# A change to a kernel

A Trainium2 kernel in raw Bass. Each change is traced through the code before it is run; then its result is given, and at the end why.

## The inputs

From the reference program:

~~~python
D_MODEL = 1024
BATCH = 1
SEQ = 128
DEPTH = 4
DEC_BATCH = 1
DEC_SEQ = 128
PAST_LEN = 128
GRID_W = 64
N_MIXERS = 3
N_DN = (DEPTH + 2) // 3
N_SC = (DEPTH + 1) // 3
N_NA = DEPTH // 3
N_DENSE = (DEPTH + 1) // 2
N_MOE = DEPTH // 2
DN_DK = 128
DN_DV = 128
DN_HEADS = D_MODEL // DN_DK
DN_CONV = 3
DN_CHUNK = 64
SC_CONV = 3
NA_HD = 64
NA_HEADS = D_MODEL // NA_HD
WIN_H = 8
WIN_W = 16
NA_QB = WIN_W
NA_KB = 2 * WIN_W
D_FF = 2816
N_EXPERTS = 8
TOP_K = 2
D_FF_EXPERT = 1408
EPS = 1e-6
NEG_INF = -1e30
kernel_name = "hybrid_diffusion_trunk_step"
~~~

The reference program's inputs, by name, type and shape:

~~~text
x_prompt: float32 [1, 128, 1024]
x_sample: float32 [1, 128, 1024]
state_dn: float32 [1, 2, 2, 8, 128, 128]
cache_na_k: float32 [1, 1, 16, 128, 64]
cache_na_v: float32 [1, 1, 16, 128, 64]
c: float32 [1, 1024]
c_ctx: float32 [1024]
ada_w: float32 [4, 1024, 6144]
ada_b: float32 [4, 6144]
norm_mix: float32 [4, 1024]
norm_ffn: float32 [4, 1024]
dn_w_in: float32 [2, 1024, 4096]
dn_w_ab: float32 [2, 1024, 32]
dn_conv: float32 [2, 3, 3072]
dn_a_log: float32 [2, 2, 8]
dn_dt_bias: float32 [2, 2, 8]
dn_norm: float32 [2, 128]
dn_w_out: float32 [2, 1024, 1024]
sc_w_in: float32 [1, 1024, 3072]
sc_conv: float32 [1, 3, 1024]
sc_w_out: float32 [1, 1024, 1024]
na_w_qkv: float32 [1, 1024, 3072]
na_q_norm: float32 [1, 64]
na_k_norm: float32 [1, 64]
na_rpb: float32 [1, 16, 15, 31]
na_w_out: float32 [1, 1024, 1024]
ff_w_gu: float32 [2, 1024, 5632]
ff_w_down: float32 [2, 2816, 1024]
moe_router: float32 [2, 1024, 8]
moe_w_gu: float32 [2, 8, 1024, 2816]
moe_w_down: float32 [2, 8, 1408, 1024]
~~~

## The kernel

This version passes the check below. Parts that the changes do not touch are left out, as marked.

~~~python
from contextlib import ExitStack
import numpy as np
import concourse.bass as bass
from concourse import mybir
ALU = mybir.AluOpType
ACT = mybir.ActivationFunctionType
AX = mybir.AxisListType
F32 = mybir.dt.float32
P = 128
DM = 1024
KC = DM // P
T = 128
NT = 2 * T
DEPTH = 4
H = 8
# ... lines 16 to 22 stand in the diff
SLOTS = 11
SLOT = 3072
SCR = 3
LEV = 6
KIND = ["dn", "sc", "na", "dn"]
C_ID, C_ONE, C_TF, C_TB, C_BLK, C_NAM, C_LEV = 0, 128, 256, 384, 512, 640, 768
C_RK = C_LEV + LEV * 2 * P
NCONST = C_RK + NE * NE
def shape_constants():
# ... lines 32 to 42 left out
    for l in range(LEV):
        b = 1 << l
        m = ((i // (2 * b)) == (j // (2 * b))) & ((i // b) % 2 == 1) & ((j // b) % 2 == 0)
        c[:, C_LEV + 2 * l * P:C_LEV + (2 * l + 1) * P] = m
# ... lines 47 to 56 stand in the diff
            for _ in range(n):
                while ptr in held:
                    ptr = (ptr + 1) % SLOTS
                landed[ptr] += 16 * dmas
                self.slot.append(ptr)
                self.before.append(holder[ptr])
                self.arrived.append(landed[ptr])
# ... lines 64 to 70 stand in the diff
                self.scratch[l] = s0
# ... lines 72 to 80 stand in the diff
                k += 1
# ... lines 82 to 91 left out
PLAN = Plan()
DN_LAYERS = [l for l in range(DEPTH) if KIND[l] == "dn"]
def trunk(nc, a, outs):
    y_p, y_s, new_dn, new_k, new_v = outs
    with ExitStack() as ctx:
        def sb(name, shape):
            return ctx.enter_context(nc.sbuf_tensor(name, shape, F32))
        def sem(name):
            return ctx.enter_context(nc.semaphore(name))
        ring = sb("ring", [P, SLOTS, SLOT])
# ... lines 102 to 113 stand in the diff
        arow = sb("arow", [P, 32])
        sm = sb("sm", [P, 24, 32])
        ps = ctx.enter_context(nc.psum_tensor("ps", [P, 8, 512], F32))
        rpad = nc.dram_tensor("rpb_rows", (NH * 3, GRID_W * 127), F32, kind="Internal").ap()
        ident = cst[:, C_ID:C_ID + P]
        ones = cst[:, C_ONE:C_ONE + P]
# ... lines 120 to 126 left out
        def wk(off, *dims):
            n = int(np.prod(dims))
            assert off + n <= 10240
            v = work[:, off:off + n]
            if len(dims) == 1:
                return v
            names = "abcd"[:len(dims)]
            return v.rearrange("p (%s) -> p %s" % (" ".join(names), " ".join(names)),
                               **dict(zip(names, dims)))
        def scratch(l, off, *dims):
            s0 = PLAN.scratch[l]
            v = ring[:, s0:s0 + SCR, :].rearrange("p s n -> p (s n)")[:, off:off + int(np.prod(dims))]
            assert off + int(np.prod(dims)) <= SCR * SLOT
            if len(dims) == 1:
                return v
            names = "abcd"[:len(dims)]
            return v.rearrange("p (%s) -> p %s" % (" ".join(names), " ".join(names)),
                               **dict(zip(names, dims)))
        mixT = wk(0, KC, NT)
        W1, W2, W3, W4 = 2048, 4096, 6144, 8192
        xtok = wk(0, 2, DM)
# ... lines 148 to 154 stand in the diff
        y_e = wk(5120, DM)
        G_sel, G_cmb = wk(6144, 2, P), wk(6400, 2, P)
# ... lines 157 to 165 left out
        qT, kT, zT = wk(W1, KC, NT), wk(W2, KC, NT), wk(W3, KC, NT)
        vtok = wk(W4, H, 2, P)
# ... lines 168 to 176 stand in the diff
        state_out = [sem("state_out0"), sem("state_out1")]
        kv_out, y_out = sem("kv_out"), sem("y_out")
        unit_done = sem("unit_done")
        p_pro, p_ss, p_gu, p_ab, p_at = (sem("p_" + n) for n in ("pro", "ss", "gu", "ab", "at"))
        d_ae, d_ar = sem("d_ae"), sem("d_ar")
        p_l2, p_vt, p_kt, p_ct, p_fin = (sem("p_" + n) for n in ("l2", "vt", "kt", "ct", "fin"))
# ... lines 183 to 190 stand in the diff
            sem("d_" + n) for n in ("dec", "qd", "m", "u", "r0", "y", "z", "v"))
        d_loc, d_max, d_p, d_pt = (sem("d_" + n) for n in ("loc", "max", "p", "pt"))
        a_chain, a_pro, a_sq, a_rs, a_h, a_pj, a_sl, a_silu, a_l2sq, a_l2n, a_l2r, a_gate = (
            sem("a_" + n) for n in ("chain", "pro", "sq", "rs", "h", "pj", "sl", "silu", "l2sq", "l2n", "l2r", "gate"))
        a_dec, a_qe, a_t, a_o = (sem("a_" + n) for n in ("dec", "qe", "t", "o"))
        a_cp, a_exp, a_pt, a_mix = (sem("a_" + n) for n in ("cp", "exp", "pt", "mix"))
        o_z = sem("o_z")
        moe_in = [sem(f"moe_in{x}") for x in range(SLOTS)]
        moe = {n: sem(f"m_{n}") for n in
             ("p_gu", "p_tr", "p_down", "p_sc", "p_st", "p_ga", "p_ht", "p_rt",
# ... lines 201 to 207 stand in the diff
        VT0, KT0 = {0: 0, 2: 4, 3: 8}, {0: 0, 2: 2, 3: 4}
        MIX0 = {0: 0, 1: 4, 3: 8}
# ... lines 210 to 220 stand in the diff
            n = int(np.prod(dims))
            v = sm[:, i, 0:n]
            if len(dims) == 1:
                return v
            names = "abcd"[:len(dims)]
            return v.rearrange("p (%s) -> p %s" % (" ".join(names), " ".join(names)),
                               **dict(zip(names, dims)))
        DTB, EXPA, U_, BCP, MAX0, AU, EX, LN1, EB, G_, B1, BETA, GC, TG, EG, KD, NEG_EG, BKD = range(18)
        LG, CMB, MX4, GQ, SEL, MX = range(18, 24)
# ... lines 230 to 234 left out
        def S0(l): return scratch(l, 5120, 2, H, P)
        def STG(l, p): return scratch(l, 7168 + 256 * p, 2, P)
# ... lines 237 to 242 stand in the diff
        def RS(l, b): return scratch(l, (8192 if KIND[l] == "na" else 3584) + 512 * b, 512)
        def SS(p): return scratch(2, 4096 + 768 * p, 2, 384)
# ... lines 245 to 251 left out
        def _(sp):
# ... lines 253 to 255 left out
            done = [0]
            def slot_free(n):
                if PLAN.before[n] is None:
                    return
                free(*PLAN.before[n])
            def free(kind, m):
# ... lines 262 to 268 left out
                else:
                    sp.wait_ge(d_mix, 4 if m == 0 else 12)
                    for out in state_out:
                        sp.wait_ge(out, 64 if m == 0 else 128)
            def panel(n, w, n0, width):
                slot_free(n)
# ... lines 275 to 280 stand in the diff
                sp.dma_start(g, gate).then_inc(landed, 16)
                sp.dma_start(v, up).then_inc(landed, 16)
# ... lines 283 to 298 stand in the diff
                    c = it * DFE + j * P
                    ffn_unit(PLAN.slot[n0 + j], slot_in[PLAN.slot[n0 + j]],
# ... lines 301 to 303 left out
                def expert(it, j):
                    gu, dn = a["moe_w_gu"][l // 2], a["moe_w_down"][l // 2]
# ... lines 306 to 336 left out
        def _(po):
            def rows(k, r0, src):
                po.dma_start(prow[r0:r0 + src.shape[0], k, 0:src.shape[1]], src).then_inc(par_in, 16)
# ... lines 340 to 347 left out
            for j in range(3):
                rows(5, 8 * j, a["sc_conv"][0, j].rearrange("(n p) -> n p", p=P))
# ... lines 350 to 357 stand in the diff
                    .then_inc(small_in, 16)
# ... lines 359 to 407 left out
        def _(pe):
            def mm(out, lhsT, rhs, start=True, stop=True, **kw):
                return pe.matmul(out, lhsT, rhs, start=start, stop=stop, **kw)
            def arrive(n):
                pe.wait_ge(slot_in[PLAN.slot[n]], PLAN.arrived[n])
            pe.wait_ge(consts_in, 16)
            pe.wait_ge(x_in, 32)
            for b in range(4):
                for k in range(2):
                    for g in range(2):
                        c = 2 * b + k
# ... lines 419 to 456 stand in the diff
                    ins = mm(ps[:, 7, 0:NT], ones, hT[:, k, :], k == 0, k == KC - 1)
                ins.then_inc(p_ss, 1)
            def project(n, b, rhs, s=None):
                arrive(n)
                w = ring[:, PLAN.slot[n], 0:KC * 256].rearrange("p (k n) -> p k n", k=KC)
                for c in range(2):
                    for k in range(KC):
                        if s is not None and c == 0:
                            pe.wait_ge(d_h, 8 * s + k + 1)
                            pe.wait_ge(a_h, 8 * s + k + 1)
                        ins = mm(ps[:, b, c * NT:(c + 1) * NT], w[:, k, c * P:(c + 1) * P], rhs[:, k, :],
# ... lines 468 to 477 stand in the diff
                    pe.wait_ge(a_l2n, L20[l] + w - 1)
                mm(ps[:, src_bank, :], mat, SQ(l, w % 2)).then_inc(p_l2, 1)
            def deltanet(l):
                i = DN_LAYERS.index(l)
                u = PLAN.first[l]["in"]
# ... lines 483 to 489 stand in the diff
                        mm(ps[:, 6, 32 * g:32 * g + 32], hT[:, k, g * P:(g + 1) * P], wab[:, k, :],
                           k == 0, k == KC - 1)
                mm(ps[:, 6, 64:96], ones[0:1, :], arow[0:1, :]).then_inc(p_ab, 1)
                pe.wait_ge(a_sl, SL0[l] + 12)
                for m in range(4):
                    if m >= 2:
                        pe.wait_ge(d_vt, VT0[l] + m - 1)
                    for c in range(4):
                        h, g = 2 * m + c // 2, c % 2
# ... lines 499 to 506 stand in the diff
                    for c in range(4):
                        ins = pe.transpose(ps[:, 4 + m, c * P:(c + 1) * P], kT[:, 4 * m + c, 0:P], ident)
# ... lines 509 to 537 left out
                    def f(h, p, hd, X, Y, Z):
                        if lev == 0:
                            pe.wait_ge(d_qd, hd + 1)
                            pe.wait_ge(a_qe, hd + 1)
                        else:
                            pe.wait_ge(d_u, nth(hd, lev - 1))
                        for c, d, g in combos():
                            ins = pe.transpose(cols(X, c), UU(l, p)[:, c, :], ident)
                        ins.then_inc(p_t, 1)
                    return f
                def s_m(lev):
                    def f(h, p, hd, X, Y, Z):
                        pe.wait_ge(a_t, nth(hd, lev - 1))
                        for c, d, g in combos():
                            ins = mm(cols(X, c), AT(l, p)[:, c, :], TT(l, p)[:, c, :])
                        ins.then_inc(p_m, 1)
                    return f
                def s_mu(lev):
                    def f(h, p, hd, X, Y, Z):
                        pe.wait_ge(d_m, nth(hd, lev - 1))
                        for c, d, g in combos():
                            ins = mm(cols(Y, c), MM(l, p)[:, c, :], UU(l, p)[:, c, :])
                        ins.then_inc(p_mu, 1)
# ... lines 561 to 590 left out
                steps = [s_kk, s_t(0)]
                for lev in range(1, LEV):
# ... lines 593 to 601 stand in the diff
            def shortconv(l):
                u = PLAN.first[l]["in"]
                for n in range(12):
                    j, part = n // 3, n % 3
                    if n >= 2:
                        m = n - 2
                        if m % 3 == 2:
# ... lines 609 to 622 stand in the diff
                        ins = pe.transpose(ps[:, 6 + m, c * P:(c + 1) * P],
                                           kctok[:, (4 * m + c) * P:(4 * m + c + 1) * P], ident)
                    ins.then_inc(p_ct, 1)
                pe.wait_ge(a_pj, PJ0[l] + 12)
                for m in range(4):
                    if m >= 2:
                        pe.wait_ge(d_vt, VT0[l] + m - 1)
                    for c in range(4):
                        ch, g = 4 * (m % 2) + c, m // 2
# ... lines 632 to 639 stand in the diff
                    for c in range(4):
                        ins = pe.transpose(ps[:, 4 + m, c * P:(c + 1) * P], kT[:, 4 * m + c, 0:P], ident)
# ... lines 642 to 647 stand in the diff
                        pe.wait_ge(d_loc, j - 1)
# ... lines 649 to 683 left out
            done = [0]
# ... lines 685 to 799 left out
            def ffn(l):
# ... lines 801 to 827 left out
                with pe.Fori(1, revs) as it:
                    gate_up(it, 0, False)
                    down(it - 1, SLOTS - 1)
                    for j in range(1, SLOTS):
                        gate_up(it, j, False)
# ... lines 833 to 840 stand in the diff
                (experts if l % 2 else ffn)(l)
            pe.wait_ge(d_x, 8 * DEPTH)
# ... lines 843 to 848 left out
        def _(act):
            chained = [0]
            def link(ins):
                chained[0] += 1
                ins.then_inc(a_chain, 1)
# ... lines 854 to 867 stand in the diff
                f(rstd[:], rstd[:], ACT.Exp, scale=-0.5).then_inc(a_rs, 1)
# ... lines 869 to 876 stand in the diff
                n = len(srcs)
                for w in range(0, n + 2, 2):
# ... lines 879 to 884 left out
                    if w >= 2:
# ... lines 886 to 892 left out
                        for v in both:
                            act.wait_ge(a_l2n, L20[l] + v + 1)
                            f(RS(l, v % 2), RS(l, v % 2), ACT.Exp, scale=-0.5).then_inc(a_l2r, 1)
            def deltanet(l):
                i = DN_LAYERS.index(l)
                u = PLAN.first[l]["in"]
                dest = [pair(t, w) for t in (qT, kT, mixT) for w in range(4)]
# ... lines 900 to 906 stand in the diff
                            f(CB(l, w % 2).rearrange("p c g n -> p (c g) n")[:, :, 1:129], ps4(w % 2),
                              ACT.Copy).then_inc(a_pj, 1)
                        else:
                            f(pair(zT, w - 12), ps[:, w % 2, :], ACT.Silu).then_inc(a_pj, 1)
# ... lines 911 to 944 left out
                steps = [s_qe, s_dec] + [s_t(x) for x in range(LEV - 1)] + [s_o]
# ... lines 946 to 949 left out
                groups(l, [pair(mixT, m) for m in range(4)], 8, 1.0 / P,
                       lambda w: act.wait_ge(a_o, H * (i + 1)) if w == 0 else None)
            def shortconv(l):
                u = PLAN.first[l]["in"]
                for j in range(4):
# ... lines 955 to 968 stand in the diff
                def soft(j):
# ... lines 970 to 976 left out
                def expo(j):
                    p = j % 2
                    act.wait_ge(d_max, j + 1)
                    for hh in range(2):
                        for m, (x, y) in enumerate(((0, 2 * P), (2 * P, 3 * P))):
                            ins = f(SS(p)[:, hh, x:y], SS(p)[:, hh, x:y], ACT.Exp,
                                    bias=sv(MX4, 32)[:, 8 * p + 2 * m + hh:8 * p + 2 * m + hh + 1],
# ... lines 984 to 997 left out
            done = [0]
# ... lines 999 to 1062 left out
        def _(dve):
            chained = [0]
            def link(ins):
                chained[0] += 1
                ins.then_inc(d_chain, 1)
# ... lines 1068 to 1125 stand in the diff
                for tap, first in ((1, True), (0, False), (2, False)):
# ... lines 1127 to 1135 left out
            def deltanet(l):
# ... lines 1137 to 1159 left out
                for m in range(4):
                    dve.wait_ge(p_vt, VT0[l] + m + 1)
                    cp(vtok[:, 2 * m:2 * m + 2].rearrange("p h g n -> p (h g n)"), ps[:, 4 + m % 2, :]).then_inc(d_vt, 1)
                for w in range(8):
# ... lines 1164 to 1169 stand in the diff
                for g in range(2):
                    stt(sv(G_, 2, 2, H)[:, :, g, :], sv(B1, 2, 2, H)[:, :, g, :], -1.0, expa, ALU.mult, ALU.mult)
                link(ts(sv(EB, 32), sv(EB, 32), 1.0, None, ALU.add))
                dve.reciprocal(sv(BETA, 32), sv(EB, 32)).then_inc(d_gate, 1)
# ... lines 1174 to 1182 left out
                def col(k, d, g, h):
# ... lines 1184 to 1217 left out
                    def f(h, p, hd, X, Y, Z):
                        dve.wait_ge(p_m, nth(hd, lev - 1))
                        halves(ps4(X), level(lev), MM(l, p), ALU.mult).then_inc(d_m, 1)
                    return f
                def s_u(lev):
                    def f(h, p, hd, X, Y, Z):
                        dve.wait_ge(p_mu, nth(hd, lev - 1))
                        tt(UU(l, p), UU(l, p), ps4(Y), ALU.subtract).then_inc(d_u, 1)
# ... lines 1226 to 1245 left out
                steps = [s_dec, s_qd]
# ... lines 1247 to 1256 stand in the diff
                    ins = stt(t, t, par[:, 4 + l, 72:73], RS(l, m % 2), ALU.mult, ALU.mult)
                    ins.then_inc(d_l2, 1)
                    dve.wait_ge(d_l2, L20[l] + 8 + m + 1)
                    tt(t, t, pair(zT, m), ALU.mult).then_inc(d_mix, 1)
            def shortconv(l):
# ... lines 1262 to 1265 left out
                link(ins)
# ... lines 1267 to 1273 stand in the diff
                    dve.wait_ge(d_prod, j + 1)
# ... lines 1275 to 1277 left out
                    tt(mixT[:, 2 * j:2 * j + 2, :], sc_y[:, b], sc_b[:, b], ALU.mult).then_inc(d_mix, 1)
# ... lines 1279 to 1284 stand in the diff
                for m in range(4):
                    dve.wait_ge(p_vt, VT0[l] + m + 1)
                    cp(na_vtok[:, m // 2, 512 * (m % 2):512 * (m % 2) + 512], ps[:, 4 + m % 2, :]).then_inc(d_vt, 1)
                link(ts(sv(GQ, 2)[:, 1:2], par[:, 6, 0:1], sv(GQ, 2)[:, 0:1], None, ALU.mult))
                for w in range(8):
                    t = pair(qT if w < 4 else kT, w % 4)
# ... lines 1291 to 1296 stand in the diff
                def local(j):
# ... lines 1298 to 1325 left out
            done = [0]
# ... lines 1327 to 1369 left out
            def experts(l):
# ... lines 1371 to 1429 left out
                for b in range(4):
# ... lines 1431 to 1437 stand in the diff
                c0, revs = FFN0[l], DFF // DFE
# ... lines 1439 to 1446 left out
                with dve.Fori(1, revs) as it:
                    for j in range(SLOTS):
# ... lines 1449 to 1457 stand in the diff
                norm(2 * l + 1)
# ... lines 1459 to 1480 left out
~~~

## The check

Each version is built for the chip and then run in the instruction-level simulator with its race detector on. The run must end, and the outputs must be finite and agree with the reference within bounds. A version can fail by a data race, a semaphore race, a deadlock, NaN or inf, wrong values, a read of memory that it has not written, or a refusal by the build. The simulator fills memory that was never written with NaN and refuses most reads of bytes that still belong to an earlier tile.

## Change 1, to the kernel above

~~~diff
--- before.py
+++ after.py
@@ -16,7 +16,7 @@
 NH = 16
 HD = 64
 DFF, DFE, NE, TOP_K = 2816, 1408, 8, 2
-N_PAR = 12 + 8 + 3 + 4 + 2
+N_PAR = 12 + 8 + 3 + 4
 GRID_W, WIN_H, WIN_W = 64, 8, 16
 EPS = 1e-6
 NEG = -1e30
@@ -47,10 +47,29 @@
         c[:, C_LEV + (2 * l + 1) * P:C_LEV + (2 * l + 2) * P] = m.T
     c[:, C_RK:] = (np.arange(NE)[:, None] > np.arange(NE)[None, :]).reshape(-1)
     return c
+N_IN = {"dn": 16, "sc": 12, "na": 12}
+ADA_K, ADA_T = KC, 3
+ADA_N = ADA_K * ADA_T
+EARLY, GATES, CORE, NA_IN, NA_GATES = 8, 16, 48, 8, 16
+def sequence(l):
+    ada = [("ada", x) for x in range(ADA_N * DEPTH)]
+    units = [("in", i) for i in range(N_IN[KIND[l]])]
+    if l == 0:
+        units = ada[:EARLY] + units + ada[EARLY:EARLY + GATES + CORE]
+    if KIND[l] == "na":
+        late = ada[EARLY + GATES + CORE:]
+        mixed = []
+        for i, u in enumerate(units):
+            mixed.append(u)
+            if 1 <= i <= NA_IN:
+                mixed.append(late[i - 1])
+        units = mixed + late[NA_IN:]
+    return units + [("out", i) for i in range(4)]
 class Plan:
     def __init__(self):
         self.first, self.slot, self.before, self.arrived = [], [], [], []
         self.scratch, self.scratch_before, self.moe_slot, self.moe_before = {}, {}, {}, {}
+        self.ada = {}
         holder, landed, ptr, held, k = [None] * SLOTS, [0] * SLOTS, 0, [], 0
         def add(n, dmas):
             nonlocal ptr
@@ -64,7 +83,7 @@
                 holder[ptr] = ("unit", len(self.slot) - 1)
                 ptr = (ptr + 1) % SLOTS
         for l in range(DEPTH):
-            f = {}
+            f = {"in": {}, "out": {}}
             if KIND[l] != "sc":
                 s0 = ptr if ptr + SCR <= SLOTS else 0
                 held = list(range(s0, s0 + SCR))
@@ -72,9 +91,9 @@
                 kinds = [holder[x] for x in held if holder[x]]
                 self.scratch_before[l] = ("moe" if any(k == "moe" for k, _ in kinds) else
                                           max([m for _, m in kinds], default=None))
-            for name, n, d in (("ada", 16, 1), ("in", {"dn": 16, "sc": 12, "na": 12}[KIND[l]], 1), ("out", 4, 1)):
-                f[name] = len(self.slot)
-                add(n, d)
+            for name, i in sequence(l):
+                (self.ada if name == "ada" else f[name])[i] = len(self.slot)
+                add(1, 1)
             if KIND[l] != "sc":
                 for s in held:
                     holder[s] = ("scratch", k)
@@ -102,12 +121,11 @@
         xT = sb("xT", [P, KC, NT])
         hT = sb("hT", [P, KC, NT])
         cst = sb("cst", [P, NCONST])
-        par = sb("par", [P, 9, P])
-        mod = sb("mod", [P, 6 * KC, 2])
-        gsc = sb("gsc", [P, 2, KC, 2])
+        par = sb("par", [P, 8, P])
+        mods = sb("mods", [P, DEPTH, 6 * KC, 2])
+        gscs = sb("gscs", [P, DEPTH, 2, KC, 2])
         csil = sb("csil", [P, 2, KC])
         eps = sb("eps", [P, 1])
-        rstd = sb("rstd", [P, NT])
         work = sb("work", [P, 10240])
         wab = sb("wab", [P, KC, 32])
         rout = sb("rout", [P, KC, NE])
@@ -148,7 +166,7 @@
         prow = wk(2048, 9, P)
         gate_s = wk(W1, 3, NT)
         act_s = wk(W1 + 768, 3, NT)
-        ada_rows = wk(W2, 2, 384)
+        rstd = wk(W1 + 1536, NT)
         h_tok = wk(0, 2, DM)
         xg = wk(2048, KC, P)
         y_sum = wk(3072, KC, NT)
@@ -168,9 +186,9 @@
         ktok = hT[:, 0:4, :].rearrange("p a b -> p (a b)").rearrange("p (h n) -> p h n", h=H)
         na_bias = wk(W3, NH, P)
         na_vtok = wk(W4, 2, DM)
-        rpb_sb = wk(W4, 127)
+        rpb_sb = wk(W4 + 512, 127)
         slot_in = [sem(f"slot_in{i}") for i in range(SLOTS)]
-        consts_in, x_in, par_in = sem("consts_in"), sem("x_in"), sem("par_in")
+        consts_in, x_in, par_in, c_in = sem("consts_in"), sem("x_in"), sem("par_in"), sem("c_in")
         small_in = sem("small_in")
         s0_in, ctx_in, rpb_in, rpb_rows, bias_in = (sem("s0_in"), sem("ctx_in"), sem("rpb_in"),
                                                     sem("rpb_rows"), sem("bias_in"))
@@ -183,8 +201,8 @@
         p_kk, p_m, p_mu, p_t, p_y, p_z, p_tz, p_o = (
             sem("p_" + n) for n in ("kk", "m", "mu", "t", "y", "z", "tz", "o"))
         p_s, p_pt, p_av = sem("p_s"), sem("p_pt"), sem("p_av")
-        d_chain, d_pro, d_mod, d_x, d_h, d_prod, d_act, d_mix, d_conv, d_l2, d_vt, d_kt, d_ct = (
-            sem("d_" + n) for n in ("chain", "pro", "mod", "x", "h", "prod", "act", "mix", "conv", "l2",
+        d_chain, d_pro, d_x, d_h, d_prod, d_act, d_mix, d_conv, d_l2, d_vt, d_kt, d_ct = (
+            sem("d_" + n) for n in ("chain", "pro", "x", "h", "prod", "act", "mix", "conv", "l2",
                                     "vt", "kt", "ct"))
         d_gate, d_fin = sem("d_gate"), sem("d_fin")
         d_dec, d_qd, d_m, d_u, d_r0, d_y, d_z, d_v = (
@@ -201,7 +219,7 @@
               "a_silu", "a_at", "a_y", "a_s", "a_xg", "a_ht", "a_lg",
               "d_act", "d_y", "d_sc", "d_gc", "d_g", "d_xg", "d_ht", "d_sel", "d_np", "d_lg")}
         ctx.enter_context(nc.allow_non_contiguous_dma("weight panels and small parameters"))
-        IN_UNITS = {"dn": 16, "sc": 12, "na": 12}
+        PE_STEPS, AT_STEP = 20, [0, 0, 2, 3, 5, 6, 8, 9, 11, 12, 14, 15, 16, 17, 18]
         PJ0 = {0: 0, 1: 16, 2: 24, 3: 36}
         SL0 = {0: 0, 3: 12}
         L20 = {0: 0, 2: 12, 3: 20}
@@ -210,11 +228,14 @@
         SMALL = {0: 48, 1: 64, 3: 112}
         FFN0 = {0: 0, 2: 22}
         FB = [0, 1, 7]
-        ROWS = [64, 64, 64, 64, 73, 24, 2, 73, 16]
+        ROWS = [64, 64, 64, 64, 73, 24, 2, 73]
         def last_in(j):
             return 3 if j >= 3 else {0: 2, 1: 2, 2: 5}[j]
         def nth(hd, k):
             return 2 * (LEV - 1) * (hd // 2) + 2 * k + hd % 2 + 1
+        def spread(pairs, x, n):
+            at = n * pairs + x
+            return (at + 1) * CORE // (n * H // 2) > at * CORE // (n * H // 2)
         def ps4(b):
             return ps[:, b, :].rearrange("p (c n) -> p c n", c=4)
         def sv(i, *dims):
@@ -237,6 +258,10 @@
         def QE(l, p): return scratch(l, 7680 + 256 * p, 2, P)
         def R0(l, p): return scratch(l, 8192 + 256 * p, 2, P)
         def VS(l, p): return scratch(l, 8704 + 256 * p, 2, P)
+        def ROWS512(l, core=False):
+            if KIND[l] == "na":
+                return scratch(l, 4096, 512)
+            return hT[:, 4:6, :].rearrange("p k n -> p (k n)") if core else scratch(l, 4608, 512)
         def CB(l, b): return scratch(l, 520 * b, 2, 2, 130)
         def CY(l, b): return scratch(l, 1040 + 512 * b, 2, NT)
         def SQ(l, b): return scratch(l, (7168 if KIND[l] == "na" else 2560) + 512 * b, 512)
@@ -275,6 +300,12 @@
                 dst = ring[:, PLAN.slot[n], 0:KC * width].rearrange("p (k n) -> p k n", k=KC)
                 sp.dma_start(dst, w[:, n0:n0 + width].rearrange("(k p) n -> p k n", p=P)) \
                     .then_inc(slot_in[PLAN.slot[n]], 16)
+            def rows(i):
+                n, l, t, k = PLAN.ada[i], i // ADA_N, i // ADA_K % ADA_T, i % ADA_K
+                slot_free(n)
+                sp.dma_start(ring[:, PLAN.slot[n], 0:2048],
+                             a["ada_w"][l, k * P:(k + 1) * P, 2048 * t:2048 * (t + 1)]) \
+                    .then_inc(slot_in[PLAN.slot[n]], 16)
             def ffn_unit(s, landed, gate, up, down):
                 g = ring[:, s, 0:KC * P].rearrange("p (k n) -> p k n", k=KC)
                 v = ring[:, s, KC * P:2 * KC * P].rearrange("p (k n) -> p k n", k=KC)
@@ -283,16 +314,17 @@
                 sp.dma_start(ring[:, s, 2 * KC * P:SLOT], down).then_inc(landed, 16)
             for l in range(DEPTH):
                 f = PLAN.first[l]
-                for i in range(16):
-                    panel(f["ada"] + i, a["ada_w"][l], 384 * i, 384)
                 w_in, w_out = {"dn": (a["dn_w_in"][l // 3], a["dn_w_out"][l // 3]),
                                "sc": (a["sc_w_in"][0], a["sc_w_out"][0]),
                                "na": (a["na_w_qkv"][0], a["na_w_out"][0])}[KIND[l]]
-                for i in range(IN_UNITS[KIND[l]]):
-                    c = 4 * (i % 3) + i // 3 if KIND[l] == "sc" else i
-                    panel(f["in"] + i, w_in, 256 * c, 256)
-                for i in range(4):
-                    panel(f["out"] + i, w_out, 256 * i, 256)
+                for name, i in sequence(l):
+                    if name == "ada":
+                        rows(i)
+                    elif name == "in":
+                        c = 4 * (i % 3) + i // 3 if KIND[l] == "sc" else i
+                        panel(f["in"][i], w_in, 256 * c, 256)
+                    else:
+                        panel(f["out"][i], w_out, 256 * i, 256)
                 n0 = f["ffn"]
                 def dense(it, j):
                     gu, dn = a["ff_w_gu"][l // 2], a["ff_w_down"][l // 2]
@@ -350,8 +382,6 @@
             for half in range(2):
                 for r, nm in enumerate(("na_q_norm", "na_k_norm")):
                     po.dma_start(prow[r:r + 1, 6, half * HD:(half + 1) * HD], a[nm]).then_inc(par_in, 16)
-            rows(8, 0, a["c_ctx"].rearrange("(n p) -> n p", p=P))
-            rows(8, 8, a["c"][0].rearrange("(n p) -> n p", p=P))
             def dn_small(j):
                 po.dma_start(wab[:], a["dn_w_ab"][j].rearrange("(k p) n -> p k n", p=P)).then_inc(small_in, 16)
                 po.dma_start(arow[0:1, 0:16], a["dn_a_log"][j:j + 1].rearrange("o d h -> o (d h)")) \
@@ -419,38 +449,28 @@
                         ins = pe.transpose(ps[:, 2 + b, (2 * k + g) * P:(2 * k + g + 1) * P],
                                            xtok[:, g, c * P:(c + 1) * P], ident)
                 ins.then_inc(p_pro, 1)
-            pe.wait_ge(par_in, 16 * N_PAR)
-            for k, r in enumerate(ROWS):
-                ins = pe.transpose(ps[:, [0, 1, 6][k // 4], (k % 4) * P:(k % 4) * P + r],
-                                   prow[0:r, k, :], ident[0:r, 0:r])
-            ins.then_inc(p_pro, 1)
-            pe.wait_ge(a_pro, 1)
-            def ada(l):
-                f = PLAN.first[l]["ada"]
-                pe.wait_ge(d_mod, l)
-                for i in range(17):
-                    if i < 16:
-                        arrive(f + i)
-                        if i >= 2:
-                            pe.wait_ge(d_ae, 16 * l + i - 1)
-                        w = ring[:, PLAN.slot[f + i], :].rearrange("p (k n) -> p k n", k=KC)
-                        for m in range(2):
-                            for j in range(4):
-                                k = 2 * j + m
-                                ins = mm(ps[32 * j:32 * j + 2, i % 2, 0:384], csil[:, :, k], w[:, k, :],
-                                         m == 0, m == 1)
-                        ins.then_inc(unit_done, 1)
-                    if i >= 1:
-                        t = i - 1
-                        pe.wait_ge(d_ae, 16 * l + t + 1)
-                        if t >= 2:
-                            pe.wait_ge(d_ar, 16 * l + t - 1)
-                        for c in range(3):
-                            ins = pe.transpose(ps[:, 6 + t % 2, c * P:(c + 1) * P],
-                                               ada_rows[:, t % 2, c * P:(c + 1) * P], ident)
-                        ins.then_inc(p_at, 1)
+            pe.wait_ge(c_in, 32)
+            pe.transpose(ps[:, 1, 0:16], prow[0:16, 8, :], ident[0:16, 0:16]).then_inc(p_pro, 1)
+            ada_next, ada_turned = [0], [0]
+            def ada_turn(tr, buf):
+                t = ada_turned[0]
+                ada_turned[0] += 1
+                pe.wait_ge(d_ae, t + 1)
+                for c in range(4):
+                    ins = pe.transpose(ps[:, tr, c * P:(c + 1) * P], buf[:, c * P:(c + 1) * P], ident)
+                ins.then_inc(p_at, 1)
+            def ada(acc, tr, buf):
+                i = ada_next[0]
+                ada_next[0] += 1
+                n, k = PLAN.ada[i], i % ADA_K
+                if k == 0 and ada_turned[0] < i // ADA_K:
+                    ada_turn(tr, buf)
+                arrive(n)
+                for q in range(4):
+                    ins = mm(ps[32 * q:32 * q + 2, acc, :], csil[:, :, k],
+                             ring[:, PLAN.slot[n], 512 * q:512 * q + 512], k == 0, k == ADA_K - 1)
+                ins.then_inc(unit_done, 1)
             def norm(s):
-                pe.wait_ge(d_ar, 16 * (s // 2 + 1))
                 for k in range(KC):
                     if k % 4 == 0:
                         pe.wait_ge(a_sq, 2 * s + k // 4 + 1)
@@ -468,10 +488,11 @@
                                  k == 0, k == KC - 1)
                 ins.then_inc(unit_done, 1)
             def out_proj(l):
+                pe.wait_ge(d_ar, ada_turned[0])
                 for i in range(4):
                     if i >= 2:
                         pe.wait_ge(d_x, 8 * l + i - 1)
-                    project(PLAN.first[l]["out"] + i, i % 2, mixT)
+                    project(PLAN.first[l]["out"][i], i % 2, mixT)
             def sums(l, w, src_bank, mat):
                 pe.wait_ge(a_l2sq, L20[l] + w + 1)
                 if w >= 2:
@@ -483,7 +504,7 @@
                 for w in range(16):
                     if w >= 2:
                         pe.wait_ge(a_pj, PJ0[l] + w - 1)
-                    project(u + w, w % 2, hT, 2 * l if w == 0 else None)
+                    project(u[w], w % 2, hT, 2 * l if w == 0 else None)
                 pe.wait_ge(small_in, SMALL[l])
                 for g in range(2):
                     for k in range(KC):
@@ -499,8 +520,14 @@
                         ins = pe.transpose(ps[:, 4 + m % 2, c * P:(c + 1) * P],
                                            mixT[:, h, g * P:(g + 1) * P], ident)
                     ins.then_inc(p_vt, 1)
+                pe.wait_ge(a_pj, PJ0[l] + 16)
                 for w in range(8):
                     sums(l, w, 2 + w % 2, ones)
+                    if l == 0:
+                        for _ in range(GATES // 8):
+                            ada(0, 1, ROWS512(l))
+                if l == 0:
+                    ada_turn(1, ROWS512(l))
                 pe.wait_ge(d_vt, VT0[l] + 4)
                 pe.wait_ge(d_l2, L20[l] + 8)
                 for m in range(2):
@@ -593,9 +620,13 @@
                     steps += [s_m(lev), s_mu(lev)] + ([s_t(lev)] if lev < LEV - 1 else [])
                 steps += [s_y, s_z, s_tz, s_o]
                 for h0 in range(0, H, 2):
-                    for step in steps:
+                    for x, step in enumerate(steps):
                         for p in range(2):
                             step(h0 + p, p, H * i + h0 + p, 2 + 2 * p, 3 + 2 * p, 6 + p)
+                        if l == 0 and spread(h0 // 2, x, len(steps)):
+                            ada(0, 1, ROWS512(l, True))
+                if l == 0:
+                    ada_turn(1, ROWS512(l, True))
                 for m in range(4):
                     sums(l, 8 + m, 2 + m % 2, ones)
                 pe.wait_ge(d_mix, MIX0[l] + 4)
@@ -609,14 +640,17 @@
                             pe.wait_ge(d_prod, m // 3 + 1)
                         else:
                             pe.wait_ge(a_pj, PJ0[l] + 2 * (m // 3) + m % 3 + 1)
-                    project(u + n, n % 2, hT, 2 * l if n == 0 else None)
+                    project(u[n], n % 2, hT, 2 * l if n == 0 else None)
                 pe.wait_ge(d_mix, MIX0[l] + 4)
             def attention(l):
                 u = PLAN.first[l]["in"]
                 for w in range(12):
                     if w >= 2:
                         pe.wait_ge(a_pj, PJ0[l] + w - 1)
-                    project(u + w, w % 2, hT, 2 * l if w == 0 else None)
+                    project(u[w], w % 2, hT, 2 * l if w == 0 else None)
+                    if 1 <= w <= NA_IN:
+                        ada(2, 3, ROWS512(l))
+                ada_turn(3, ROWS512(l))
                 pe.wait_ge(ctx_in, 32)
                 for m in range(2):
                     for c in range(4):
@@ -632,8 +666,12 @@
                         ins = pe.transpose(ps[:, 4 + m % 2, c * P:(c + 1) * P],
                                            mixT[:, ch, g * P:(g + 1) * P], ident)
                     ins.then_inc(p_vt, 1)
+                pe.wait_ge(d_ar, ada_turned[0])
                 for w in range(8):
                     sums(l, w, 2 + w % 2, blk64)
+                    for _ in range(NA_GATES // 8):
+                        ada(0, 1, ROWS512(l))
+                ada_turn(1, ROWS512(l))
                 pe.wait_ge(d_vt, VT0[l] + 4)
                 pe.wait_ge(d_l2, L20[l] + 8)
                 for m in range(2):
@@ -642,6 +680,7 @@
                     ins.then_inc(p_kt, 1)
                 pe.wait_ge(d_ct, 2)
                 pe.wait_ge(d_kt, KT0[l] + 2)
+                pe.wait_ge(d_ar, ada_turned[0])
                 def scores(j):
                     p = j % 2
                     if j >= 2:
@@ -833,8 +872,17 @@
                         down(it, j - 1)
                 down(revs - 1, SLOTS - 1, stop=True)
             for l in range(DEPTH):
-                ada(l)
                 norm(2 * l)
+                if l == 0:
+                    pe.wait_ge(a_pro, 1)
+                    for _ in range(EARLY):
+                        ada(0, 1, ROWS512(0))
+                    pe.wait_ge(par_in, 16 * N_PAR)
+                    for k, r in enumerate(ROWS):
+                        ins = pe.transpose(ps[:, 4 + k // 4, (k % 4) * P:(k % 4) * P + r],
+                                           prow[0:r, k, :], ident[0:r, 0:r])
+                    ins.then_inc(p_pro, 1)
+                    ada_turn(1, ROWS512(0))
                 {"dn": deltanet, "sc": shortconv, "na": attention}[KIND[l]](l)
                 out_proj(l)
                 norm(2 * l + 1)
@@ -854,14 +902,16 @@
                 act.wait_ge(a_chain, chained[0])
             def f(out, in_, fn, **kw):
                 return act.activation(out, in_, fn, **kw)
-            act.wait_ge(d_pro, 6)
-            f(csil[:].rearrange("p g k -> p (g k)"), par[:, 8, 0:16], ACT.Silu).then_inc(a_pro, 1)
+            act.dma_start(prow[0:8, 8, :], a["c_ctx"].rearrange("(n p) -> n p", p=P)).then_inc(c_in, 16)
+            act.dma_start(prow[8:16, 8, :], a["c"][0].rearrange("(n p) -> n p", p=P)).then_inc(c_in, 16)
+            act.wait_ge(d_pro, 5)
+            f(csil[:].rearrange("p g k -> p (g k)"), sv(LG, 16), ACT.Silu).then_inc(a_pro, 1)
             def norm(s):
                 for half in range(2):
                     if s > 0:
                         act.wait_ge(d_x, 4 * s - 2 + 2 * half)
                     else:
-                        act.wait_ge(d_pro, 6)
+                        act.wait_ge(d_pro, 4)
                     f(hT[:, 4 * half:4 * half + 4, :], xT[:, 4 * half:4 * half + 4, :], ACT.Square).then_inc(a_sq, 1)
                 act.wait_ge(p_ss, s + 1)
                 link(f(rstd[:], ps[:, 7, 0:NT], ACT.Ln, scale=1.0 / DM, bias=eps[:, 0:1]))
@@ -869,8 +919,8 @@
                 l, m = s // 2, s % 2
                 for k in range(KC):
                     act.wait_ge(d_h, 8 * s + k + 1)
-                    f(hT[:, k, P:NT], mixT[:, k, P:NT], ACT.Identity, scale=gsc[:, m, k, 1:2],
-                      bias=mod[:, 24 * m + k, 1:2]).then_inc(a_h, 1)
+                    f(hT[:, k, P:NT], mixT[:, k, P:NT], ACT.Identity, scale=gscs[:, l, m, k, 1:2],
+                      bias=mods[:, l, 24 * m + k, 1:2]).then_inc(a_h, 1)
             def group(l, w, src, scale):
                 f(SQ(l, w % 2), src, ACT.Square).then_inc(a_l2sq, 1)
             def groups(l, srcs, w0, scale, ready):
@@ -900,7 +950,7 @@
                 act.wait_ge(d_conv, 13 * i + 1)
                 for w in range(17):
                     if w < 16:
-                        act.wait_ge(unit_done, u + w + 1)
+                        act.wait_ge(unit_done, u[w] + 1)
                         if w < 12:
                             if w >= 2:
                                 act.wait_ge(d_conv, 13 * i + w)
@@ -955,14 +1005,14 @@
                     if j >= 2:
                         act.wait_ge(d_mix, MIX0[l] + j - 1)
                     for part, t in ((0, sc_b), (1, sc_c)):
-                        act.wait_ge(unit_done, u + 3 * j + part + 1)
+                        act.wait_ge(unit_done, u[3 * j + part] + 1)
                         f(t[:, j % 2].rearrange("p c n -> p (c n)"), ps[:, (3 * j + part) % 2, :],
                           ACT.Copy).then_inc(a_pj, 1)
             def attention(l):
                 u = PLAN.first[l]["in"]
                 dest = [pair(t, w) for t in (qT, kT, mixT) for w in range(4)]
                 for w in range(12):
-                    act.wait_ge(unit_done, u + w + 1)
+                    act.wait_ge(unit_done, u[w] + 1)
                     f(dest[w], ps[:, w % 2, :], ACT.Copy).then_inc(a_pj, 1)
                 groups(l, [pair(qT, w) for w in range(4)] + [pair(kT, w) for w in range(4)], 0, 1.0 / HD,
                        lambda w: act.wait_ge(a_pj, PJ0[l] + 12) if w == 0 else None)
@@ -1068,58 +1118,57 @@
                 dve.wait_ge(d_chain, chained[0])
             tt, ts, stt, cp = dve.tensor_tensor, dve.tensor_scalar, dve.scalar_tensor_tensor, dve.tensor_copy
             dve.memset(eps[:], EPS)
+            dve.memset(ps[:, 0, :], 0.0)
             for b in range(4):
                 dve.wait_ge(p_pro, b + 1)
                 cp(pair(xT, b), ps[:, 2 + b, :]).then_inc(d_pro, 1)
             dve.wait_ge(p_pro, 5)
-            dve.wait_ge(consts_in, 16)
-            for k, r in enumerate(ROWS):
-                ins = cp(par[:, k, 0:r], ps[:, [0, 1, 6][k // 4], (k % 4) * P:(k % 4) * P + r])
-            link(ins)
-            link(dve.memset(ps[:, 0:2, 0:384], 0.0))
-            ts(sv(GQ, 2)[:, 0:1], ones[:, 0:1], float(HD) ** -0.5, None, ALU.mult).then_inc(d_pro, 2)
-            def modulation(l):
-                dve.wait_ge(d_x, 8 * l)
-                for i in range(17):
-                    if i < 16:
-                        dve.wait_ge(unit_done, PLAN.first[l]["ada"] + i + 1)
-                        if i >= 2:
-                            dve.wait_ge(p_at, 16 * l + i - 1)
-                        cp(ada_rows[:, i % 2, :], ps[:, i % 2, 0:384]).then_inc(d_ae, 1)
-                    if i >= 1:
-                        t = i - 1
-                        dve.wait_ge(p_at, 16 * l + t + 1)
-                        part = ps[:, 6 + t % 2, 0:384].rearrange("p (c j m) -> p c m j", c=3, j=4)
-                        dve.tensor_reduce(mod[:, 3 * t:3 * t + 3, :], part[:, :, 0:2, :], AX.X, ALU.add) \
-                            .then_inc(d_ar, 1)
-                dve.wait_ge(d_ar, 16 * (l + 1))
-                if l == 0:
-                    dve.wait_ge(d_pro, 6)
-                link(tt(mod[:], mod[:],
-                        par[:, l, 0:48, None].to_broadcast([P, 48, 2]), ALU.add))
-                for m in range(2):
-                    ins = stt(gsc[:, m], mod[:, 24 * m + 8:24 * m + 16, :], 1.0,
-                              par[:, l, 48 + 8 * m:56 + 8 * m, None].to_broadcast([P, KC, 2]), ALU.add, ALU.mult)
-                ins.then_inc(d_mod, 1)
-                dve.wait_ge(d_mod, l + 1)
+            cp(sv(LG, 16), ps[:, 1, 0:16]).then_inc(d_pro, 1)
+            def parameters():
+                dve.wait_ge(p_pro, 6)
+                dve.wait_ge(consts_in, 16)
+                for k, r in enumerate(ROWS):
+                    ins = cp(par[:, k, 0:r], ps[:, 4 + k // 4, (k % 4) * P:(k % 4) * P + r])
+                link(ins)
+                link(ts(sv(GQ, 2)[:, 0:1], ones[:, 0:1], float(HD) ** -0.5, None, ALU.mult))
+            ada_out, ada_in = [0], [0]
+            def ada_rows(acc, buf):
+                t = ada_out[0]
+                ada_out[0] += 1
+                dve.wait_ge(unit_done, PLAN.ada[ADA_K * (t + 1) - 1] + 1)
+                cp(buf, ps[:, acc, :]).then_inc(d_ae, 1)
+            def modulation(tr):
+                i = ada_in[0]
+                ada_in[0] += 1
+                l, t = i // ADA_T, i % ADA_T
+                dve.wait_ge(p_at, i + 1)
+                new = mods[:, l, 16 * t:16 * t + 16, :].rearrange("p (q s) g -> p s q g", q=4)
+                bias = par[:, l, 16 * t:16 * t + 16].rearrange("p (q s) -> p s q", q=4)[:, :, :, None]
+                got = ps[:, tr, :].rearrange("p (s q r) -> p s q r", s=4, q=4)[:, :, :, 0:2]
+                tt(new, got, bias.to_broadcast([P, 4, 4, 2]), ALU.add).then_inc(d_ar, 1)
+                if t != 1:
+                    m = t // 2
+                    dve.wait_ge(d_ar, i + 1)
+                    link(stt(gscs[:, l, m], mods[:, l, 24 * m + 8:24 * m + 16, :], 1.0,
+                             par[:, l, 48 + 8 * m:56 + 8 * m, None].to_broadcast([P, KC, 2]), ALU.add, ALU.mult))
             def norm(s):
                 m = s % 2
                 dve.wait_ge(a_rs, s + 1)
                 for k in range(KC):
                     link(tt(mixT[:, k, :], xT[:, k, :], rstd[:], ALU.mult))
-                    ts(hT[:, k, 0:P], mixT[:, k, 0:P], gsc[:, m, k, 0:1], mod[:, 24 * m + k, 0:1],
+                    ts(hT[:, k, 0:P], mixT[:, k, 0:P], gscs[:, s // 2, m, k, 0:1], mods[:, s // 2, 24 * m + k, 0:1],
                        ALU.mult, ALU.add).then_inc(d_h, 1)
-            def residual(b, bank, col):
+            def residual(l, b, bank, col):
                 for c in range(2):
                     for g in range(2):
                         k = 2 * b + c
                         ins = stt(xT[:, k, g * P:(g + 1) * P], ps[:, bank, c * NT + g * P:c * NT + (g + 1) * P],
-                                  mod[:, col + k, g:g + 1], xT[:, k, g * P:(g + 1) * P], ALU.mult, ALU.add)
+                                  mods[:, l, col + k, g:g + 1], xT[:, k, g * P:(g + 1) * P], ALU.mult, ALU.add)
                 ins.then_inc(d_x, 1)
             def out_proj(l):
                 for i in range(4):
-                    dve.wait_ge(unit_done, PLAN.first[l]["out"] + i + 1)
-                    residual(i, i % 2, 16)
+                    dve.wait_ge(unit_done, PLAN.first[l]["out"][i] + 1)
+                    residual(l, i, i % 2, 16)
             def conv(ys, xs, ws):
                 def v(t):
                     return t.rearrange("p (g n) -> p g n", g=2)
@@ -1164,6 +1213,13 @@
                     t = pair(qT if w < 4 else kT, w % 4)
                     dve.wait_ge(a_l2r, L20[l] + w + 1)
                     stt(t, t, float(P) ** -0.5 if w < 4 else 1.0, RS(l, w % 2), ALU.mult, ALU.mult).then_inc(d_l2, 1)
+                    if l == 0:
+                        if w == 4:
+                            modulation(1)
+                        if w in (3, 7):
+                            ada_rows(0, ROWS512(l))
+                if l == 0:
+                    modulation(1)
                 dve.wait_ge(a_gate, 2 * i + 1)
                 link(tt(sv(B1, 32), sv(MAX0, 32), sv(LN1, 32), ALU.add))
                 expa = sv(EXPA, 16).rearrange("p (d h) -> p d h", d=2)
@@ -1247,10 +1303,24 @@
                 for lev in range(1, LEV):
                     steps += [s_m(lev), s_u(lev)]
                 steps += [s_y, s_z, s_v]
+                done = 0
                 for h0 in range(0, H, 2):
-                    for step in steps:
+                    for x, step in enumerate(steps):
                         for p in range(2):
                             step(h0 + p, p, H * i + h0 + p, 2 + 2 * p, 3 + 2 * p, 6 + p)
+                        if l == 0:
+                            now = sum(spread(y // PE_STEPS, y % PE_STEPS, PE_STEPS)
+                                      for y in range(PE_STEPS * (h0 // 2) + AT_STEP[x] + 1))
+                            if ada_in[0] < ada_out[0] and now > done:
+                                modulation(1)
+                            if now // ADA_K > done // ADA_K:
+                                ada_rows(0, ROWS512(l, True))
+                            done = now
+                if l == 0:
+                    if ada_in[0] < ada_out[0]:
+                        modulation(1)
+                    ada_rows(0, ROWS512(l, True))
+                    modulation(1)
                 for m in range(4):
                     dve.wait_ge(a_l2r, L20[l] + 8 + m + 1)
                     t = pair(mixT, m)
@@ -1267,7 +1337,7 @@
                 for j in range(4):
                     b = j % 2
                     dve.wait_ge(a_pj, PJ0[l] + 2 * j + 2)
-                    dve.wait_ge(unit_done, u + 3 * j + 3)
+                    dve.wait_ge(unit_done, u[3 * j + 2] + 1)
                     tt(sc_cu[:, b].rearrange("p c g n -> p (c g) n")[:, :, 1:129],
                        sc_c[:, b].rearrange("p c (g n) -> p (c g) n", g=2), ps4((3 * j + 2) % 2),
                        ALU.mult).then_inc(d_prod, 1)
@@ -1279,6 +1349,8 @@
             def attention(l):
                 dve.wait_ge(bias_in, 64)
                 link(tt(na_bias, na_bias, cst[:, None, C_NAM:C_NAM + P].to_broadcast([P, NH, P]), ALU.add))
+                ada_rows(2, ROWS512(l))
+                modulation(3)
                 for m in range(2):
                     dve.wait_ge(p_ct, m + 1)
                     cp(kctxT[:, 4 * m:4 * m + 4, :].rearrange("p c n -> p (c n)"), ps[:, 6 + m, :]).then_inc(d_ct, 1)
@@ -1291,6 +1363,11 @@
                     dve.wait_ge(a_l2r, L20[l] + w + 1)
                     stt(t, t, sv(GQ, 2)[:, 1:2] if w < 4 else par[:, 6, 1:2], RS(l, w % 2),
                         ALU.mult, ALU.mult).then_inc(d_l2, 1)
+                    if w == 4:
+                        modulation(1)
+                    if w in (3, 7):
+                        ada_rows(0, ROWS512(l))
+                modulation(1)
                 for m in range(2):
                     dve.wait_ge(p_kt, KT0[l] + m + 1)
                     cp(ktok_na[:, 512 * m:512 * m + 512], ps[:, 4 + m, :]).then_inc(d_kt, 1)
@@ -1431,7 +1508,7 @@
                     for k in (2 * b, 2 * b + 1):
                         for g in range(2):
                             t = slice(g * P, (g + 1) * P)
-                            ins = stt(xT[:, k, t], y_sum[:, k, t], mod[:, 40 + k, g:g + 1], xT[:, k, t],
+                            ins = stt(xT[:, k, t], y_sum[:, k, t], mods[:, l, 40 + k, g:g + 1], xT[:, k, t],
                                       ALU.mult, ALU.add)
                     ins.then_inc(d_x, 1)
             def ffn(l):
@@ -1449,9 +1526,12 @@
                         unit(it, j, False)
                 dve.wait_ge(unit_done, PLAN.first[l]["ffn"] + SLOTS * revs)
                 for b in range(4):
-                    residual(b, 2 + b, 40)
+                    residual(l, b, 2 + b, 40)
             for l in range(DEPTH):
-                modulation(l)
+                if l == 0:
+                    parameters()
+                    ada_rows(0, ROWS512(0))
+                    modulation(1)
                 norm(2 * l)
                 {"dn": deltanet, "sc": shortconv, "na": attention}[KIND[l]](l)
                 out_proj(l)
~~~

### Trace

1. The diff in order:
   - `N_PAR` drops by 2.
   - `sequence` and `Plan` re-index the units: 96 `ada` row-units, with `first["in"]` and `first["out"]` now dicts.
   - `mods`/`gscs` are per layer, `par` shrinks, and `rstd` moves into `work`.
   - `rpb_sb` moves, `c_in` is new, `d_mod` goes.
   - `ROWS512` buffers are added.
   - SP gets `rows(i)`; the `c` loads move to the ACT queue.
   - PE gets `ada`/`ada_turn` on banks 0/1 (2/3 for the first eight units in attention).
   - DVE gets `parameters`, `ada_rows`, `modulation`, and residuals read `mods[:, l, ...]`.

2. SBUF per partition, in floats: `par` -128, `mod`→`mods` +288, `gsc`→`gscs` +96, `rstd` -256. The net is 0, so space is unchanged.

3. Do plan order and PE order agree? In layer 0, `ada[:8]`, 16 `in`, then `ada[8:72]`, since 8+16+48=72. PE issues 8 early, 16 projections, 2 per `w` for 8 trips, then 48 in the core. In layer 2 a late unit follows `in` 1..8, then 16 more; PE calls `ada(2, 3, ...)` for `1 <= w <= NA_IN`, then 2 per sum. Each increments `unit_done` once, and consumers use `u[w] + 1`. The numbering agrees.

4. Startup. Does anything read unwritten bytes? ACT loads `prow[0:16, 8, :]`; PE waits `c_in` 32 and transposes to bank 1; DVE copies it to `sv(LG, 16)` with `d_pro` 5; ACT makes `csil`. `N_PAR`=27 matches the removal of two `rows(8, ...)` loads. Each ada matmul writes only rows 32q..32q+1, while `cp(buf, ps[:, acc, :])` reads all 128. `dve.memset(ps[:, 0, :], 0.0)` precedes `d_pro` 5, hence `a_pro`, hence `ada`. Bank 2 in layer 2 was filled by earlier layers. Closed.

5. Parameter transposes now go to banks 4 and 5, which held x transposes. PE reaches them after `a_pro`, which follows `d_pro` 5, so DVE has copied those banks. Bank 1 is free by the same wait. Does startup deadlock? PE `norm(0)` needs only `a_sq`, which ACT issues after `csil`; DVE waits for `p_pro` 6, which PE reaches after the early units and `par_in`. No cycle.

6. Are modulation indices right? Row 32q+g, column 512q+128c+p of turn t lands at `ps[p, 128c+32q+g]`; `got` reads (s=c, q, r=0:2), and `new` writes index 16t+4q+s. The global column is 2048t+512q+128c, chunk 16t+4q+c. They agree. Turn 0 yields 0..15 for `gscs` m=0 (8..15); turn 2 yields 32..47 for m=1 (32..39). Operands have three free dimensions, with one tensor in PSUM, inside the Trainium skill's limit of one PSUM tensor input per VectorE instruction.

7. Are mods read before they land on the same engine? For t=1 there is no wait after the add. In layer 0 `modulation` i=2 waits `d_ar` 3, later than i=1, before any residual. The `gscs` writes are linked. Closed.

8. Gates phase, layer 0. i=8..15 run at w=0..3; at w=4, i=16 has k=0, `ada_turned`=1 < 2, so PE waits `d_ae` 2. DVE supplies it after w=3, needing `a_l2r` 4, that is, sums 2 and 3, already issued. ACT's squares 4,5 need only these too. At w=4 DVE does `modulation(1)`, waiting `p_at` 2, issued before sums(5). Turn 2 waits `d_ae` 3, behind the earlier bank-1 read in the FIFO, which the Trainium skill states is strict for VectorE. The new wait `a_pj` `PJ0[l] + 16` closes the question of ACT still reading banks 0/1 for `zT`.

9. Core: does the interleave deadlock? After step at, the count is floor(0.6(at+1)).
   - The 8th unit is at 13, and the turn is with the 9th at 14. DVE step x=10 (`AT_STEP` 14) moves 7→9 and copies; it needs PE step 14 only, which precedes that turn. Modulation comes at x=12 with count 10.
   - The 16th is at 26 and the turn at 28 (pair 1, step 8). DVE x=5 (AT 6) copies, x=6 (AT 8) modulates.
   - The 24th is at 39 and the turn at 41. In pair 1, x=14 reaches only 23, so the copy falls to pair 2, x=0 (at 40, count 24). The turn follows step 1, which needs `d_qd`; DVE supplies it next. Modulation is at x=2, count 25.
   - The 32nd repeats the first pattern at 53/54, the 40th the second at 66/68.
   - The 48th is at 79; DVE's tail copies and modulates, PE's tail turns.
   
   Nine turns on each side; none waits backwards.

10. Is bank 0 overwritten early? Every k=0 `ada` follows a turn that waited `d_ae` for the preceding group. Bank 1 is rewritten after a `d_ae` that DVE issues behind its previous modulation. The core uses banks 2..7. `out_proj` waits `d_ar` for all turns before `project` takes banks 0/1.

11. `ROWS512`: layer 0 early and gates at 4608..5119, between `RS` (ending 4608) and `S0` (5120). The core uses `hT[:, 4:6]`; `ktok` is `hT[:, 0:4]`, and the `hT` readers (projections, `wab`) precede the ada units in PE order, which DVE's `unit_done` wait covers. Every reuse follows a `p_at` wait. Aliases in left-out lines cannot be checked.

12. Attention. The buffer at 4096..4607 overlaps `SS`; `pe.wait_ge(d_ar, ada_turned[0])` before scores closes it. Banks 2/3 are released by the same wait before the sums. At w=4, i=88 waits `d_ae` 11, given by DVE after w=3. PE's `ada_turn(3, ...)` waits for DVE, which waits `bias_in`; the printed lines show no dependence of that load on later PE work.

13. `rstd` now sits at 3584..3839, inside `qT` and `y_sum`, above `act_s` (ending 3584) and `prow` (ending 3200). ACT writes it after `p_ss`, which needs both squares, so `d_x` is complete and `y_sum` has been read. `qT` is written only after `unit_done`, which needs all eight `d_h`, each behind its `rstd` read. Closed.

14. The removed `d_ar` wait in PE `norm` guarded bank 7 after transposes; those now use banks 1 or 3. FFN use of bank 7 ends before `d_x`, which `a_sq` implies.

15. No fault is met in the printed lines. The riskiest access is the core's bank 0 reuse with its DVE copy, closed by `pe.wait_ge(d_ae, t + 1)` and the step arithmetic. The remaining risk is in left-out aliases and waits, such as those touching `rpb_sb` or `p_pro`. The forecast is a pass.

Verdict before the run: it passes the check (chance of passing: 77 in 100).

### Result

The version passed the check. It also gave the right result on a Trainium2 chip.

## Why change 1 passed

A near version deadlocked:

~~~text
DeadlockException: Deadlock detected!
simulate(): machine quiescent with 61 timeline(s) still parked — deadlock:
  core 0 I-1202: parked on SemWait { wait: SyncWait { sync_type: semaphore, id: 190, ant_name: Some("a_o"), wait_mode: sem_ge_imm, wait_value: Some(1), wait_reg: None }, receive_overhead_ns: 8 }
  core 0 I-158: parked on SemWait { wait: SyncWait { sync_type: semaphore, id: 125, ant_name: Some("unit_done"), wait_mode: sem_ge_imm, wait_value: Some(48), wait_reg: None }, receive_overhead_ns: 0 }
[cut]
~~~

From that version to this one:

~~~diff
--- before.py
+++ after.py
@@ -167,5 +167,5 @@
         gate_s = wk(W1, 3, NT)
         act_s = wk(W1 + 768, 3, NT)
-        rstd = wk(W4, NT)
+        rstd = wk(W1 + 1536, NT)
         h_tok = wk(0, 2, DM)
         xg = wk(2048, KC, P)
@@ -220,5 +220,5 @@
               "d_act", "d_y", "d_sc", "d_gc", "d_g", "d_xg", "d_ht", "d_sel", "d_np", "d_lg")}
         ctx.enter_context(nc.allow_non_contiguous_dma("weight panels and small parameters"))
-        PE_STEPS, AT_STEP = 19, [0, 1, 3, 4, 6, 7, 9, 10, 12, 13, 15, 16, 17, 18, 18]
+        PE_STEPS, AT_STEP = 20, [0, 0, 2, 3, 5, 6, 8, 9, 11, 12, 14, 15, 16, 17, 18]
         PJ0 = {0: 0, 1: 16, 2: 24, 3: 36}
         SL0 = {0: 0, 3: 12}
@@ -1318,4 +1318,7 @@
                             done = now
                 if l == 0:
+                    if ada_in[0] < ada_out[0]:
+                        modulation(1)
+                    ada_rows(0, ROWS512(l, True))
                     modulation(1)
                 for m in range(4):
~~~

The easiest break was the order between PE's interleaved `ada` units and DVE's `ada_rows`, which blocks DVE's own recurrence steps. The line that keeps it right is `PE_STEPS, AT_STEP = 20, [0, 0, 2, 3, ...]`: PE's `steps` has 20 entries, and each DVE step is mapped to the PE step that feeds it.

The near version used 19 and a shifted table. DVE's count, floor(48(at+1)/76), reached 8 at 12, after its `s_m(4)`, so it called `ada_rows` there. That waits on `ada` unit 31, plan unit 47: `unit_done` 48, the value parked in I-158. That may be DVE's wait, or SP's wait to reuse unit 47's slot; the message names no engine, and either one shows that unit 47 was never issued.

PE issues that eighth core unit only after its step 13, `s_t(4)`, which first waits `d_u` from `s_u(4)`. DVE issues `s_u(4)` after the blocked wait: a cycle. The `a_o` wait is likely downstream.

In this version DVE copies after `s_m(5)`, past `s_u(4)`. Its in-loop count now stops at 47, so the tail's `ada_rows(0, ROWS512(l, True))` takes the last group. The rule comes from the code: an in-order engine must not wait for a unit that needs its own later step.

The trace in hindsight. The forecast was right. Step 9 decided it: the 8th unit at 13, the turn at 14, DVE's 7→9 at `AT_STEP` 14, the 24th at 39, the 48th at 79 and nine turns each recount correctly. Step 10 is false in "Every `k=0` `ada` follows a turn": the first, i=0, follows none, and the memset before `d_pro` 5 protects it, as step 4 says. Step 8's claim on ACT's squares and step 12's on `bias_in` rested partly on left-out lines, as did step 14's on FFN bank 7. The result settles those for the run, and the `rpb_sb` and `p_pro` doubts of step 15.

To carry over. When extra work is interleaved into two engines' step loops by a shared count, recount the producer's step list and check, at each consumer wait, that the awaited unit does not sit behind a producer step needing a later step of that consumer. Check also that the last group is drained when the consumer's count stops short.
